# A change to a kernel

A Trainium2 kernel in raw Bass. Each change is traced through the code before it is run; then its result is given, and at the end why.

## The inputs

From the reference program:

~~~python
D_MODEL = 1024
BATCH = 1
SEQ = 256
DEPTH = 1
HEAD_DIM = 64
N_Q_HEADS = 8
N_KV_HEADS = 2
Q_PER_KV = N_Q_HEADS // N_KV_HEADS
ATTN_WIDTH = N_Q_HEADS * HEAD_DIM
KV_WIDTH = N_KV_HEADS * HEAD_DIM
WINDOW = 128
ATT_BLOCK = 128
CHUNK = 128
N_SG_GROUPS = 8
SG_GROUP_DIM = 64
SG_WIDTH = N_SG_GROUPS * SG_GROUP_DIM
SPLIT_SIZES = (ATTN_WIDTH, KV_WIDTH, KV_WIDTH, SG_WIDTH, SG_WIDTH, D_MODEL, D_MODEL)
IN_WIDTH = sum(SPLIT_SIZES)
SPLIT_POINTS = tuple(int(v) for v in np.cumsum(SPLIT_SIZES)[:-1])
N_EXPERTS = 32
TOP_K = 4
D_EXPERT = D_MODEL
SWIGLU_LIMIT = 7.0
SWIGLU_ALPHA = 1.702
MOE_BLOCK = 256
NORM_EPS = 1e-6
kernel_name = 'hybrid_gmlp_swa_sink_moe_block'
_drawn_inputs = setup_inputs
def setup_inputs(seed: int = 0) -> dict:
    key = jax.random.key(seed)
    ks = jax.random.split(key, 28)
    L, D, E, I = DEPTH, D_MODEL, N_EXPERTS, D_EXPERT
    nrm = lambda k, shape, s: jax.random.normal(k, shape, jnp.float32) * s
    gain = lambda k, shape: 1.0 + 0.05 * jax.random.normal(k, shape, jnp.float32)
    return {
        'x': nrm(ks[0], (BATCH, SEQ, D), 1.0),
        'c': nrm(ks[1], (BATCH, D), 1.0),
        'w_mod': nrm(ks[2], (L, D, 6 * D), D ** -0.5),
        'b_mod': nrm(ks[3], (L, 6 * D), 0.02),
        'g_pre_mix': gain(ks[4], (L, D)),
        'g_post_mix': gain(ks[5], (L, D)),
        'w_in': nrm(ks[6], (L, D, IN_WIDTH), D ** -0.5),
        'b_in': nrm(ks[7], (L, IN_WIDTH), 0.02),
        'attn_sinks': nrm(ks[8], (L, N_Q_HEADS), 0.5),
        'sg_ln_g': gain(ks[9], (L, SG_WIDTH)),
        'sg_ln_b': nrm(ks[10], (L, SG_WIDTH), 0.02),
        'sg_w': nrm(ks[11], (L, N_SG_GROUPS, CHUNK, CHUNK), CHUNK ** -0.5),
        'sg_b': gain(ks[12], (L, N_SG_GROUPS, CHUNK)),
        'w_br_attn': nrm(ks[13], (L, ATTN_WIDTH, D), ATTN_WIDTH ** -0.5),
        'w_br_sg': nrm(ks[14], (L, SG_WIDTH, D), SG_WIDTH ** -0.5),
        'w_out': nrm(ks[15], (L, D, D), D ** -0.5),
        'b_out': nrm(ks[16], (L, D), 0.02),
        'g_pre_ffn': gain(ks[17], (L, D)),
        'g_post_ffn': gain(ks[18], (L, D)),
        'w_router': nrm(ks[19], (L, D, E), D ** -0.5),
        'b_router': nrm(ks[20], (L, E), 0.01),
        'w_mlp1': nrm(ks[21], (L, E, D, 2 * I), D ** -0.5),
        'b_mlp1': nrm(ks[22], (L, E, 2 * I), 0.02),
        'w_mlp2': nrm(ks[23], (L, E, I, D), I ** -0.5),
        'b_mlp2': nrm(ks[24], (L, E, D), 0.02),
    }
def setup_inputs(seed=0):
    import zlib
    import numpy as np
    out = dict(_drawn_inputs(seed))
    spreads = {}
    factors = {'b_mlp1': 5.979, 'b_mlp2': 8.0}
    for name, (base, spread) in spreads.items():
        noise = np.random.default_rng([zlib.crc32(name.encode()), seed]).standard_normal(out[name].shape)
        drawn = base * np.exp(spread * noise) if base else spread * noise
        out[name] = __import__('jax').numpy.asarray(drawn.astype(out[name].dtype))
    for name, factor in factors.items():
        out[name] = (out[name] * factor).astype(out[name].dtype)
    return out
~~~

## The kernel

This version passes the check below. Parts that the changes do not touch are left out, as marked.

~~~python
from contextlib import ExitStack
import numpy as np
import concourse.bass as bass
import concourse.mybir as mybir
F32 = mybir.dt.float32
I32 = mybir.dt.int32
ACT = mybir.ActivationFunctionType
ALU = mybir.AluOpType
AX = mybir.AxisListType
P = 128
SEQ, D = 256, 1024
TT = SEQ // P
KT = D // P
HEADS, KV_HEADS, HD = 8, 2, 64
GROUPS, SGW = 8, 512
EXPERTS, TOP_K = 32, 4
BLK = 32
MAX_BLOCKS = SEQ // BLK
HALF = 512
NQ, QW = 4, D // 4
QUARTER = 32
ALPHA, LIMIT, EPS = 1.702, 7.0, 1e-6
SLOTS, PIECE = 6, KT * D
FRONT_SLOTS = 3
FAR = 1.0e30
MASKED = -1.0e30
UNROUTED = 10000.0
MOD_EARLY, IN_PIECES, MOD_LATE = [0, 1], [2, 3, 4, 5], [6, 7, 8, 9]
BR_PIECE, OUT_PIECE, FRONT_PIECES = 10, 11, 12
V_C, V_GPREMIX, V_BQ, V_BK, V_BU, V_BG, V_ROWS = 0, 8, 16, 20, 21, 25, 41
def layer_program(nc, t, out):
    ctx = ExitStack()
    with ctx:
        def sb(name, shape, dt=F32):
            return ctx.enter_context(nc.sbuf_tensor(name, shape, dt))
        def sem(name):
            return ctx.enter_context(nc.semaphore(name))
        W = sb("weight_slots", [P, SLOTS, KT, D])
        h2 = sb("h2", [P, TT, D])
        ident = sb("ident", [P, P])
        slot_iota = sb("slot_iota", [P, SEQ])
# ... lines 42 to 44 left out
        order = sb("order", [P, EXPERTS], I32)
        nblk = sb("nblk", [P, EXPERTS], I32)
# ... lines 47 to 52 left out
        mod_late = sb("mod_late", [P, 2, HALF])
        post_rows = sb("post_rows", [P, 2, HALF])
# ... lines 55 to 63 left out
        def fb(*dims):
            n = int(np.prod(dims))
            a = front[:, place[0]:place[0] + n]
            place[0] += n
            assert place[0] <= FRONT_SLOTS * PIECE, place[0]
            names = [f"d{i}" for i in range(len(dims))]
            return a if len(dims) == 1 else a.rearrange(
                f"p ({' '.join(names)}) -> p {' '.join(names)}",
                **{n: d for n, d in zip(names, dims)})
# ... lines 73 to 106 left out
        def fcols(n):
            fs[0] += n
            assert fs[0] <= 320
            return f_small[:, fs[0] - n:fs[0]]
# ... lines 111 to 115 left out
        sink8 = fcols(HEADS)
# ... lines 117 to 123 left out
        sm = [0]
        def scols(*dims):
            n = int(np.prod(dims))
            sm[0] += n
            assert sm[0] <= 456
            a = small[:, sm[0] - n:sm[0]]
            return a if len(dims) == 1 else a.rearrange("p (a b) -> p a b", a=dims[0])
        bias_router = scols(EXPERTS)
        revidx = scols(EXPERTS)
        padded = scols(TT, EXPERTS + TOP_K)
        largest = scols(TT, 2 * TOP_K)
        chosen = scols(TT, EXPERTS)
        negtop, gsum = scols(TT), scols(TT)
        blocks_f, ends = scols(EXPERTS), scols(MAX_BLOCKS - 1)
        warm = scols(1)
        key, place_f, flip = scols(EXPERTS - 2), scols(EXPERTS - 2), scols(EXPERTS - 2)
        sumsq_f, rstd_f = scols(TT), scols(TT)
        banks = ctx.enter_context(nc.psum_tensor("banks", [P, 8, 512], F32))
        big = banks[:, 4:8, :]
        bigf = big.rearrange("p b n -> p (b n)")
        mod_ps = banks[:, 3, :]
        bank_g, bank_l, bank_y, bank_x = (banks[:, b, 0:QW] for b in range(4))
        turned_g = bank_g
        y_ps = bigf.rearrange("p (t n) -> p t n", t=TT)
        sums = big.rearrange("p q (t n) -> p q t n", t=TT)
        park = nc.dram_tensor("parked", (P, (TT + 1) * D), F32).ap()
# ... lines 150 to 154 left out
        x_in, vecs_in, bmod_in, sgw_in, cols_in = map(sem, (
            "x_in", "vecs_in", "bmod_in", "sgw_in", "cols_in"))
# ... lines 157 to 163 left out
        mod_full, mod_ready = sem("mod_full"), sem("mod_ready")
        mod_evac, modT_full, late_in, lgT_full, lgT_ready = map(sem, (
            "mod_evac", "modT_full", "late_in", "lgT_full", "lgT_ready"))
        hT_dve, hT_act = sem("hT_dve"), sem("hT_act")
        z_full, z_evac = sem("z_full"), sem("z_evac")
# ... lines 169 to 176 left out
        mod_rows_ready, rowb_full, rowb_evac = map(sem, (
            "mod_rows_ready", "rowb_full", "rowb_evac"))
# ... lines 179 to 188 left out
        table_ready, front_done, parked = sem("table_ready"), sem("front_done"), sem("parked")
# ... lines 190 to 199 left out
        def piece(w):
            return w.rearrange("(k p) n -> p k n", p=P)
# ... lines 202 to 205 left out
        w2 = t["w_mlp2"].rearrange("l e (k p) n -> (l e) p k n", p=P)
        x_dram = t["x"].rearrange("b (t p) n -> p (b t) n", p=P)
        out_dram = out.rearrange("b (t p) n -> p (b t) n", p=P)
        IN_W = t["w_in"].shape[2]
        x1_back = W[:, 0, 0:TT, :]
        row_back = W[:, 0, TT, :]
        y_out = W[:, 1, 0:TT, :]
        fsq_scratch = W[:, 1, TT:2 * TT, :]
        sq_scratch = hT.rearrange("p k s -> p (k s)").rearrange("p (t n) -> p t n", t=TT)
        piece_done = [(mod_full, 1), (mod_full, 2), (z_full, 11), (z_full, 17), (z_full, 25),
                      (z_full, 31), (mod_full, 3), (mod_full, 4), (mod_full, 5), (mod_full, 6),
                      (br_full, KT), (y_full, 2 * TT)]
        block = ctx.enter_context(nc.Block())
        @block.sync
        def _(sp):
            for n in range(FRONT_PIECES):
                s = n % FRONT_SLOTS
                if n >= FRONT_SLOTS:
                    sp.wait_ge(*piece_done[n - FRONT_SLOTS])
                if n == 1:
                    sp.wait_ge(early_issued, 1)
                if n in MOD_EARLY:
                    sp.dma_start(W[:, s], w_mod[:, :, n * D:(n + 1) * D]).then_inc(slot_full[s], 16)
                elif n == IN_PIECES[0]:
                    for h in range(2):
                        sp.dma_start(W[:, s, :, h * HALF:(h + 1) * HALF],
                                     w_in[:, :, h * HALF:(h + 1) * HALF]
                                     ).then_inc((slot_full[s], in_rest_full)[h], 16)
                    sp.sem_inc(rest_may_go, 1)
                elif n in IN_PIECES:
                    a = (n - IN_PIECES[0]) * D
                    b = min(a + D, IN_W)
                    sp.dma_start(W[:, s, :, 0:b - a], w_in[:, :, a:b]).then_inc(slot_full[s], 16)
                elif n in MOD_LATE:
                    a = (n - MOD_LATE[0] + 2) * D
                    sp.dma_start(W[:, s], w_mod[:, :, a:a + D]).then_inc(slot_full[s], 16)
                elif n == BR_PIECE:
                    sp.dma_start(W[:, s, 0:4], w_br_attn).then_inc(slot_full[s], 16)
                    sp.dma_start(W[:, s, 4:8], w_br_sg).then_inc(br_sg_full, 16)
                else:
                    sp.dma_start(W[:, s], w_out).then_inc(slot_full[s], 16)
            def load(e, half, value):
                s = 3 * half
                sp.wait_ge(g_full, value)
                sp.dma_start(W[:, s], w1[e, :, :, 0:D]).then_inc(slot_full[s], 16)
                sp.wait_ge(l_full, value)
                sp.dma_start(W[:, s + 1], w1[e, :, :, D:2 * D]).then_inc(slot_full[s + 1], 16)
                sp.wait_ge(res_full, value)
                sp.dma_start(W[:, s + 2], w2[e]).then_inc(slot_full[s + 2], 16)
            sp.wait_ge(*piece_done[FRONT_PIECES - 3])
            sp.dma_start(W[:, 0], w1[0, :, :, 0:D]).then_inc(slot_full[0], 16)
            sp.wait_ge(*piece_done[FRONT_PIECES - 2])
            sp.dma_start(W[:, 1], w1[0, :, :, D:2 * D]).then_inc(slot_full[1], 16)
            sp.wait_ge(merged_ready, KT)
            sp.dma_start(W[:, 3], w1[1, :, :, 0:D]).then_inc(slot_full[3], 16)
            sp.wait_ge(*piece_done[FRONT_PIECES - 1])
            sp.dma_start(W[:, 2], w2[0]).then_inc(slot_full[2], 16)
            sp.wait_ge(x1_ready, TT)
# ... lines 264 to 291 left out
        def _(pool):
# ... lines 293 to 315 left out
            for done in (sel_ready, gsel_ready, bsel_ready):
                pool.sem_inc(done, 1)
            pool.wait_ge(table_ready, 1)
            pool.wait_ge(gates_ready, 1)
            blk = pool.alloc_register("pool_block")
            pool.reg_mov(blk, 1)
            def turns(first, end):
                with pool.Fori(first, end) as i:
# ... lines 324 to 326 left out
                    with pool.Fori(0, n) as c:
# ... lines 328 to 330 left out
                        pool.wait_ge(gsel_ready, prev)
                        pool.sem_inc(pool_waits, 1)
                        for m in range(TT):
                            last = g.tensor_tensor(
# ... lines 335 to 337 left out
                        pool.wait_ge(distance_ready, prev)
                        pool.sem_inc(pool_waits, 1)
                        g.tensor_scalar(sel[:], sel[:], 0.0, None, ALU.is_equal).then_inc(sel_ready, 1)
                        pool.wait_ge(gm_full, prev)
                        pool.wait_ge(sel_ready, this)
                        pool.sem_inc(pool_waits, 1)
                        for m in range(TT):
                            last = g.tensor_tensor(
# ... lines 346 to 349 left out
                        pool.wait_ge(l_full, prev)
                        pool.sem_inc(pool_waits, 1)
                        g.tensor_copy(bsel[:], ident[:, bass.ds(4 * e, 4)].unsqueeze(2)
                                      .to_broadcast([P, 4, BLK])).then_inc(bsel_ready, 1)
                        pool.reg_add(blk, blk, 1)
            turns(0, 2)
# ... lines 356 to 359 left out
            pool.wait_ge(gsel_ready, total)
            pool.sem_inc(pool_waits, 1)
            g.memset(sel[:], 0.0).then_inc(sel_ready, 1)
        @block.scalar
        def _(act):
            s = nc.scalar
            def spread_vector(dst, src, done):
                act.dma_start(dst, src.rearrange("(q n) -> q n", n=QW).unsqueeze(1).to_broadcast(
                    [NQ, QUARTER, QW])).then_inc(done, 16)
            b_in = t["b_in"]
            vec_loads = [
# ... lines 371 to 377 left out
                act.dma_start(x_sb[:, m, :], x_dram[:, m, :]).then_inc(x_in, 16)
            b_mod = t["b_mod"][0]
            for i in range(2):
                spread_vector(mod_early[:, i * QW:(i + 1) * QW], b_mod[i * D:(i + 1) * D], bmod_in)
            act.dma_start(sg_rows, t["sg_w"].rearrange("l g t s -> t (l g) s")).then_inc(sgw_in, 16)
            act.sem_inc(early_issued, 1)
            act.wait_ge(rest_may_go, 1)
            for dst, src in ((bias_v, b_in[:, 640:768]), (bias_vsg, b_in[:, 1280:1792]),
                             (ln_g, t["sg_ln_g"]), (ln_b, t["sg_ln_b"]), (bias_out, t["b_out"]),
                             (bias_router, t["b_router"]), (sink8, t["attn_sinks"])):
                act.dma_start(dst, src.to_broadcast([P, src.shape[1]])).then_inc(cols_in, 16)
            for half in range(2):
                act.dma_start(sg_bias[half * HD:(half + 1) * HD],
                              t["sg_b"].rearrange("l (j h) t -> (l h) j t", h=2)[half:half + 1]
                              .to_broadcast([HD, 4, P])).then_inc(cols_in, 16)
            act.dma_start(wr, t["w_router"][0].rearrange("(k p) e -> p k e", p=P)).then_inc(cols_in, 16)
            act.dma_start(b2_sb, t["b_mlp2"][0]).then_inc(cols_in, 16)
            act.dma_start(b1q[:], t["b_mlp1"].rearrange("l e (n c) -> (l e n) c", c=HALF)
                          ).then_inc(cols_in, 16)
            for i in range(4):
                spread_vector(mod_late[:, i // 2, (i % 2) * QW:(i % 2 + 1) * QW],
# ... lines 399 to 402 left out
            act.wait_ge(warm_ready, 1)
            act.wait_ge(z_full, 1)
            s.copy(vecT[:, 0:V_ROWS], banks[:, 0, 0:V_ROWS]).then_inc(z_evac, 1)
            act.wait_ge(z_evac, 1)
# ... lines 407 to 411 left out
            def root(n, dst):
                act.wait_ge(root_in, n + 1)
                s.activation(dst, dst, ACT.Sqrt).then_inc(root_out, 1)
            root(0, rstd)
            act.wait_ge(modT_full, 1)
            for i in range(2):
                last = s.copy(modT[:, KT * i:KT * (i + 1)].rearrange("p (q j) -> p j q", j=2),
                              mod_ps[:, QW * i:QW * (i + 1)].rearrange(
                                  "p (j q n) -> p j q n", j=2, q=NQ)[:, :, :, 0])
            last.then_inc(mod_ready, 1)
            act.wait_ge(xnT_full, 1)
            act.wait_ge(mod_ready, 2)
            for k in range(KT // 2, KT):
                last = s.activation(hT[:, k, :], bigf[:, k * SEQ:(k + 1) * SEQ], ACT.Identity,
                                    bias=modT[:, k:k + 1], scale=A1[:, k:k + 1])
            last.then_inc(hT_act, 1)
            for half in range(2):
                act.wait_ge(z_full, 2 + half)
                s.copy(wT[:, 4 * half:4 * half + 4, :],
                       banks[:, 1 + half, :].rearrange("p (g t) -> p g t", g=4)
                       ).then_inc(z_evac, 1)
            def z_tile(r, dst, width, func, bias):
                act.wait_ge(z_full, r + 1)
                src = banks[:, r % 3, 0:width]
                if bias is None:
                    s.copy(dst, src).then_inc(z_evac, 1)
                else:
                    s.activation(dst, src, func, bias=bias).then_inc(z_evac, 1)
            def gate_tile(j):
                z_tile(15 + j, gate_sig[:, j, :], SEQ, ACT.Sigmoid, vecT[:, V_BG + j:V_BG + j + 1])
            def exps(b, L):
                act.wait_ge(negm_ready, 2 * b + 1)
                for h in range(HEADS):
                    last = s.activation(L[:, h, :], L[:, h, :], ACT.Exp, scale=0.125,
                                        bias=negm[:, b, h:h + 1], accum_out=den[:, b, h:h + 1])
                last.then_inc(probs_exp, 1)
                act.wait_ge(negm_ready, 2 * b + 2)
                s.activation(sinkp[:, b, :], sinkp[:, b, :], ACT.Exp).then_inc(sink_exp, 1)
# ... lines 450 to 477 left out
            for i in range(2):
                act.wait_ge(rowb_full, i + 1)
                act.wait_ge(ysg_ready, 1)
                for j, r in enumerate(((0, 2), (1, 3))[i]):
                    s.copy(rows[:, r, :].rearrange("p (q n) -> p q n", q=NQ),
                           big[:, :, j * QW:(j + 1) * QW]).then_inc(rowb_evac, 1)
            for m in range(TT):
                act.wait_ge(y_biased, 2 * m + 2)
# ... lines 486 to 504 left out
            for done in (xg_evac, xgT_ready, sig_ready, actT_ready):
                act.sem_inc(done, 1)
            act.wait_ge(table_ready, 1)
            blk = act.alloc_register("act_block")
            act.reg_mov(blk, 1)
            def gathered(count, read):
                act.wait_ge(gather_full, count)
                act.wait_ge(xturn_full, read)
                s.copy(xg_rows, bank_x).then_inc(xg_evac, 1)
                act.wait_ge(xturn_full, count)
                act.wait_ge(l_full, read)
                s.copy(xgT, bank_y).then_inc(xgT_ready, 1)
# ... lines 517 to 551 left out
        def _(dve):
            v = nc.vector
            steps = [0]
            def link(ins):
                steps[0] += 1
                ins.then_inc(dve_step, 1)
                dve.wait_ge(dve_step, steps[0])
            roots = [0]
            def rstd_of(dst, sq, n):
                link(v.tensor_scalar(dst, sq, 1.0 / n, EPS, ALU.mult, ALU.add))
                v.reciprocal(dst, dst).then_inc(root_in, 1)
                roots[0] += 1
                dve.wait_ge(root_out, roots[0])
# ... lines 565 to 570 left out
            for m in range(TT):
                v.tensor_scalar(xn[:, m, :], x_sb[:, m, :], rstd[:, m:m + 1], None,
                                ALU.mult).then_inc(xn_ready, 1)
            dve.wait_ge(mod_full, 2)
            dve.wait_ge(bmod_in, 16 * 2)
            v.tensor_tensor(mod_early, mod_early, mod_ps, ALU.add).then_inc(mod_evac, 1)
            dve.wait_ge(mod_ready, 1)
            v.scalar_tensor_tensor(out=A1, in0=modT[:, 8:16], scalar=1.0,
                                   in1=vecT[:, V_GPREMIX:V_GPREMIX + KT],
                                   op0=ALU.add, op1=ALU.mult).then_inc(mod_ready, 1)
            dve.wait_ge(mod_ready, 2)
            dve.wait_ge(xnT_full, 1)
            for k in range(KT // 2):
                last = v.tensor_scalar(hT[:, k, :], bigf[:, k * SEQ:(k + 1) * SEQ], A1[:, k:k + 1],
                                       modT[:, k:k + 1], ALU.mult, ALU.add)
            last.then_inc(hT_dve, 1)
            dve.wait_ge(cols_in, 16 * 12)
            link(v.tensor_scalar(sink8, sink8, 8.0, None, ALU.mult))
            dve.wait_ge(z_evac, 9)
            v.tensor_tensor(v_tok, v_tok, bias_v.unsqueeze(1).to_broadcast([P, TT, P]),
                            ALU.add).then_inc(v_ready, 1)
            def logits(b, L, src, dist_b):
                dve.wait_ge(scores_full, b + 1)
                for h in range(HEADS):
                    slope = 2.0 ** (-8.0 * (h + 1) / HEADS)
                    last = v.scalar_tensor_tensor(out=L[:, h, :], in0=dist_b, scalar=-8.0 * slope,
                                                  in1=src[:, (h % 2) * 4 + h // 2, :], op0=ALU.mult, op1=ALU.add)
                last.then_inc(logits_ready, 1)
                dve.wait_ge(logits_ready, b + 1)
                link(v.tensor_reduce(mx[:, b, :], L, AX.X, ALU.max))
                link(v.tensor_tensor(mx[:, b, :], mx[:, b, :], sink8, ALU.max))
                v.tensor_scalar(negm[:, b, :], mx[:, b, :], -0.125, None,
                                ALU.mult).then_inc(negm_ready, 1)
                dve.wait_ge(negm_ready, 2 * b + 1)
                v.scalar_tensor_tensor(out=sinkp[:, b, :], in0=sink8, scalar=0.125,
                                       in1=negm[:, b, :], op0=ALU.mult,
                                       op1=ALU.add).then_inc(negm_ready, 1)
            def probs(b, L, width):
                dve.wait_ge(probs_exp, b + 1)
                dve.wait_ge(sink_exp, b + 1)
                link(v.tensor_tensor(den[:, b, :], den[:, b, :], sinkp[:, b, :], ALU.add))
                link(v.reciprocal(den[:, b, :], den[:, b, :]))
                v.tensor_tensor(L, L, den[:, b, :].unsqueeze(2).to_broadcast([P, HEADS, width]),
                                ALU.mult).then_inc(probs_ready, 1)
            dve.wait_ge(consts_ready, 4)
            v.tensor_scalar(ends, slot_iota[:, 1:MAX_BLOCKS], float(BLK), 0.5, ALU.mult, ALU.add)
            logits(0, L1, bigf.rearrange("p (h k) -> p h k", h=HEADS), dist)
            dve.wait_ge(z_evac, 15)
            for m in range(TT):
                v.tensor_tensor(v_sg[:, m, :], v_sg[:, m, :], bias_vsg,
                                ALU.add).then_inc(vsg_biased, 1)
            logits(1, L0, bigf[:, 0:1024].rearrange("p (h k) -> p h k", h=HEADS), dist[:, P:2 * P])
            for m in range(TT):
                dve.wait_ge(vsg_gelu, m + 1)
                link(v.bn_stats(stats[:, m, :], v_sg[:, m, :]))
                link(v.bn_aggr(mv[:, m, :], stats[:, m, :]))
            rstd_of(ln_rstd, mv[:, :, 1], 1)
            for m in range(TT):
                link(v.tensor_scalar(v_sg[:, m, :], v_sg[:, m, :], mv[:, m, 0:1],
                                     ln_rstd[:, m:m + 1], ALU.subtract, ALU.mult))
                link(v.tensor_tensor(v_sg[:, m, :], v_sg[:, m, :], ln_g, ALU.mult))
                v.tensor_tensor(v_sg[:, m, :], v_sg[:, m, :], ln_b, ALU.add).then_inc(vsg_ready, 1)
            probs(0, L1, 2 * P)
            probs(1, L0, P)
            dve.wait_ge(late_in, 16 * 7)
            dve.wait_ge(mod_full, 4)
            link(v.tensor_tensor(mod_late[:, 0, :], mod_late[:, 0, :], mod_ps, ALU.add))
            dve.sem_inc(mod_evac, 1)
            v.tensor_tensor(mod_late[:, 0, 0:QW], mod_late[:, 0, 0:QW], post_rows[:, 0, 0:QW],
                            ALU.mult).then_inc(mod_rows_ready, 1)
            dve.wait_ge(mix_full, 1)
            link(v.tensor_tensor(
                ysgT.rearrange("p j (b q) -> p j b q", b=2),
                bigf[:, 0:1024].rearrange("p (j b q) -> p j b q", j=4, b=2),
                sg_bias.unsqueeze(2).to_broadcast([P, 4, 2, P]), ALU.add))
            v.tensor_tensor(ysgT, ysgT, uT, ALU.mult).then_inc(ysg_ready, 1)
            dve.wait_ge(mod_full, 6)
            link(v.tensor_tensor(mod_late[:, 1, :], mod_late[:, 1, :], mod_ps, ALU.add))
            v.scalar_tensor_tensor(out=mod_late[:, 1, 0:QW], in0=mod_late[:, 1, 0:QW], scalar=1.0,
                                   in1=post_rows[:, 1, 0:QW], op0=ALU.add, op1=ALU.mult)
            v.tensor_tensor(mod_late[:, 1, QW:2 * QW], mod_late[:, 1, QW:2 * QW],
                            post_rows[:, 1, QW:2 * QW], ALU.mult).then_inc(mod_rows_ready, 1)
            for n in range(KT):
                dve.wait_ge(br_full, n + 1)
                if n:
                    dve.wait_ge(merged_ready, n)
                src = banks[:, n % 3, :]
                v.tensor_tensor(mT[:, n, :], src[:, 0:SEQ], gate_sig[:, n, :],
                                ALU.mult).then_inc(dve_step, 1)
                v.tensor_tensor(branch, src[:, SEQ:2 * SEQ], gate_sig[:, 8 + n, :],
                                ALU.mult).then_inc(dve_step, 1)
# ... lines 662 to 696 left out
            link(last)
            v.tensor_scalar(negtop, largest[:, :, TOP_K], -1.0, None, ALU.mult).then_inc(negtop_ready, 1)
            dve.wait_ge(gexp_ready, 1)
            for m in range(TT):
                last = v.match_replace(padded[:, m, :], largest[:, m, :], padded[:, m, :], MASKED)
            link(last)
            v.tensor_scalar(chosen, lg, MASKED, None, ALU.is_equal).then_inc(chosen_ready, 1)
            dve.wait_ge(chosen_ready, 1)
            v.memset(y_sb, 0.0).then_inc(res_ready, 1)
# ... lines 706 to 716 left out
            full_blocks = post_rows[:].rearrange("p i n -> p (i n)")[:, 0:EXPERTS * (MAX_BLOCKS - 1)
                                                                     ].rearrange("p (e j) -> p e j", e=EXPERTS)
            over = [P, EXPERTS, MAX_BLOCKS - 1]
            link(v.tensor_tensor(full_blocks, pos_ps[:, 2, :].unsqueeze(2).to_broadcast(over),
                                 ends.unsqueeze(1).to_broadcast(over), ALU.is_gt))
            link(v.tensor_reduce(blocks_f, full_blocks, AX.X, ALU.add))
            link(v.tensor_scalar(blocks_f, blocks_f, 1.0, None, ALU.add))
            link(v.scalar_tensor_tensor(out=key, in0=pos_ps[:, 2, 2:EXPERTS], scalar=float(EXPERTS),
                                        in1=revidx[:, 2:EXPERTS], op0=ALU.mult, op1=ALU.add))
            R = EXPERTS - 2
            square = [P, R, R]
            grid = post_rows[:].rearrange("p i n -> p (i n)")[:, 0:R * R].rearrange(
                "p (a b) -> p a b", a=R)
            link(v.tensor_tensor(grid, key.unsqueeze(1).to_broadcast(square),
                                 key.unsqueeze(2).to_broadcast(square), ALU.is_gt))
            link(v.tensor_reduce(place_f, grid, AX.X, ALU.add))
            link(v.tensor_scalar(flip, place_f, -4.0, 2.0 * R - 5.0, ALU.mult, ALU.add))
            link(v.scalar_tensor_tensor(out=flip, in0=place_f, scalar=R / 2 - 1.5, in1=flip,
                                        op0=ALU.is_gt, op1=ALU.mult))
            link(v.scalar_tensor_tensor(out=place_f, in0=place_f, scalar=2.0, in1=flip,
                                        op0=ALU.mult, op1=ALU.add))
            v.tensor_copy(nblk[:, 0:2], blocks_f[:, 0:2])
            v.tensor_copy(order[:, 0:2], slot_iota[:, 0:2]).then_inc(table_ready, 1)
            link(v.tensor_scalar(place_f, place_f, 2.0, 0.0, ALU.add, ALU.max))
            for table, values in ((order, slot_iota[:, 2:EXPERTS]), (nblk, blocks_f[:, 2:EXPERTS])):
                link(v.tensor_tensor(grid, slot_iota[:, 0:R].unsqueeze(2).to_broadcast(square),
                                     place_f.unsqueeze(1).to_broadcast(square), ALU.is_equal))
                link(v.tensor_tensor(grid, grid, values.unsqueeze(1).to_broadcast(square),
                                     ALU.mult))
                link(v.tensor_reduce(key, grid, AX.X, ALU.add))
                link(v.tensor_copy(table[:, 2:EXPERTS], key))
            dve.sem_inc(order_ready, 1)
            for done in (g_ready, l_ready, gl_ready, act_ready):
                dve.sem_inc(done, 1)
            blk = dve.alloc_register("dve_block")
            dve.reg_mov(blk, 1)
            def turns(first, end):
                with dve.Fori(first, end) as i:
                    n = dve.value_load(nblk[0:1, bass.ds(i, 1)], min_val=1, max_val=MAX_BLOCKS)
                    with dve.Fori(0, n) as _c:
                        prev = dve.snap(blk)
                        this = dve.snap(prev + 1)
                        dve.wait_ge(g_full, this)
                        v.tensor_scalar(gbuf, bank_g, LIMIT, None, ALU.min).then_inc(g_ready, 1)
                        dve.wait_ge(l_full, this)
                        dve.wait_ge(act_ready, prev)
                        v.tensor_scalar(lbuf, bank_l, LIMIT, -LIMIT, ALU.min,
                                        ALU.max).then_inc(l_ready, 1)
                        dve.wait_ge(l_ready, this)
                        dve.wait_ge(g_ready, this)
# ... lines 767 to 786 left out
        def _(pe):
            mm, tr = nc.tensor.matmul, nc.tensor.transpose
            def piece_in(n):
                pe.wait_ge(slot_full[n % FRONT_SLOTS], 16 * (n // FRONT_SLOTS + 1))
                return W[:, n % FRONT_SLOTS]
            pe.wait_ge(consts_ready, 1)
            pe.wait_ge(vecs_in, 16 * 6)
            tr(banks[:, 0, 0:V_ROWS], vec_rows[0:V_ROWS, :],
               ident[0:V_ROWS, 0:V_ROWS]).then_inc(z_full, 1)
            def modulation(i, n):
                w = piece_in(n)
                at = (i % 2) * QW
                for k in range(KT):
                    for q in range(NQ):
                        last = mm(mod_ps[q * QUARTER:(q + 1) * QUARTER, at:at + QW],
                                  cact[:, k:k + 1].to_broadcast([P, QUARTER]),
                                  w[:, k, q * QW:(q + 1) * QW], start=(k == 0),
                                  stop=(k == KT - 1))
                last.then_inc(mod_full, 1)
            pe.wait_ge(cact_ready, 1)
            modulation(0, MOD_EARLY[0])
# ... lines 808 to 813 left out
            modulation(1, MOD_EARLY[1])
            pe.wait_ge(mod_evac, 1)
            for j in range(4):
                last = tr(mod_ps[:, j * P:(j + 1) * P], mod_early[:, j * P:(j + 1) * P], ident[:])
            last.then_inc(modT_full, 1)
            pe.wait_ge(sgw_in, 16)
            for half in range(2):
                for g in range(4):
                    last = tr(banks[:, 1 + half, g * P:(g + 1) * P],
                              sg_rows[:, 4 * half + g, :], ident[:])
                last.then_inc(z_full, 1)
            pe.wait_ge(hT_dve, 1)
            pe.wait_ge(hT_act, 1)
            def z_bank(r):
                pe.wait_ge(z_evac, r - 2)
                return banks[:, r % 3, :]
            def z_transposed(r, w, cols):
                b = z_bank(r)
                for k in range(KT):
                    last = mm(b[:, 0:SEQ], w[:, k, cols], hT[:, k, :], start=(k == 0),
                              stop=(k == KT - 1))
                last.then_inc(z_full, 1)
            w = piece_in(IN_PIECES[0])
            for j in range(4):
# ... lines 838 to 841 left out
            for m in range(TT):
                for k in range(KT):
                    last = mm(b[:, m * P:(m + 1) * P], hT[:, k, m * P:(m + 1) * P],
                              w[:, k, 640:768], start=(k == 0), stop=(k == KT - 1))
            last.then_inc(z_full, 1)
            for j in range(2):
                z_transposed(9 + j, w, slice(768 + j * P, 768 + (j + 1) * P))
            def scores(b, width):
                pe.wait_ge(z_evac, 8)
                pe.wait_ge(k_swapped, 1)
                q = slice(P, 2 * P) if b == 0 else slice(0, P)
                for h in range(HEADS):
                    part = slice((h % 2) * HD, (h % 2 + 1) * HD)
                    keys = kT if h % 2 == h // 4 else kT_swapped
                    at = ((h % 2) * 4 + h // 2) * width
                    last = mm(bigf[:, at:at + width], qT[part, h // 2, q],
                              keys[part, 0:width], start=True, stop=True)
                last.then_inc(scores_full, 1)
            scores(0, 2 * P)
            w = piece_in(IN_PIECES[1])
            for j in range(2):
                z_transposed(11 + j, w, slice(j * P, (j + 1) * P))
            for m in range(TT):
                b = z_bank(13 + m)
                for k in range(KT):
                    last = mm(b, hT[:, k, m * P:(m + 1) * P], w[:, k, 256:768], start=(k == 0),
                              stop=(k == KT - 1))
                last.then_inc(z_full, 1)
            for j in range(2):
                z_transposed(15 + j, w, slice(768 + j * P, 768 + (j + 1) * P))
            pe.wait_ge(logits_ready, 1)
            scores(1, P)
            w = piece_in(IN_PIECES[2])
            for j in range(8):
                z_transposed(17 + j, w, slice(j * P, (j + 1) * P))
            w = piece_in(IN_PIECES[3])
            for j in range(6):
                z_transposed(25 + j, w, slice(j * P, (j + 1) * P))
            pe.wait_ge(probs_ready, 2)
            tiles = [L0[:, h, :] for h in range(HEADS)] + [
                L1[:, h, kb * P:(kb + 1) * P] for h in range(HEADS) for kb in range(2)]
            for r in range(3):
                if r == 0:
                    pe.wait_ge(logits_ready, 2)
                if r == 2:
                    pe.wait_ge(pT_evac, 1)
                b = 1024 * (r % 2)
                for i in range(8):
                    last = tr(bigf[:, b + i * P:b + (i + 1) * P], tiles[8 * r + i], ident[:])
                last.then_inc(pT_full, 1)
                if r == 1:
                    pe.wait_ge(mod_ready, 1)
                    modulation(2, MOD_LATE[0])
            modulation(3, MOD_LATE[1])
            pe.wait_ge(v_ready, 1)
            pe.wait_ge(pT_evac, 3)
            for h in range(HEADS):
                vh = slice((h // 4) * HD, (h // 4 + 1) * HD)
                rows_h = slice((h % 2) * HD, (h % 2 + 1) * HD)
                at = 1024 + (h // 2) * SEQ
                mm(bigf[rows_h, at:at + P], v_tok[:, 0, vh], pT[:, h, :], start=True, stop=True)
                for kb in range(2):
                    last = mm(bigf[rows_h, at + P:at + 2 * P], v_tok[:, kb, vh],
                              pT[:, 8 + 2 * h + kb, :], start=(kb == 0), stop=(kb == 1))
            last.then_inc(att_full, 1)
            pe.wait_ge(vsg_ready, TT)
            pe.wait_ge(masked_w, 1)
            for g in range(GROUPS):
                rows_g = slice((g % 2) * HD, (g % 2 + 1) * HD)
                for m in range(TT):
                    at = (g // 2) * SEQ + m * P
                    last = mm(bigf[rows_g, at:at + P], v_sg[:, m, g * HD:(g + 1) * HD], wT[:, g, :],
                              start=True, stop=True)
            last.then_inc(mix_full, 1)
            pe.wait_ge(mod_evac, 2)
            modulation(4, MOD_LATE[2])
            def spread_over_partitions(i):
                pe.wait_ge(mod_rows_ready, i + 1)
                for q in range(NQ):
                    row = slice(q * QUARTER, q * QUARTER + 1)
                    last = mm(big[:, q, :], ones[row, :], mod_late[row, i, :], start=True, stop=True)
                last.then_inc(rowb_full, 1)
            pe.wait_ge(att_evac, 1)
            pe.wait_ge(ysg_ready, 1)
            spread_over_partitions(0)
            modulation(5, MOD_LATE[3])
            w = piece_in(BR_PIECE)
            pe.wait_ge(br_sg_full, 16)
            pe.wait_ge(z_evac, 31)
            for n in range(KT):
                if n >= 3:
                    pe.wait_ge(merged_ready, n - 2)
                if n == 2:
                    pe.wait_ge(rowb_evac, 2)
                    spread_over_partitions(1)
# ... lines 937 to 972 left out
            E = EXPERTS
# ... lines 974 to 984 left out
            def open_sums(quarters):
                for q in quarters:
                    for m in range(TT):
                        last = mm(sums[:, q, m, :], gT[:, m, :], b2_sb[:, q * QW:(q + 1) * QW],
                                  start=(m == 0), stop=False, skip_group_check=True)
                return last
            open_sums((0, 1))
            for done in (xturn_full, gm_full, g_full, l_full, aturn_full, res_full, combined,
                         gather_full):
                pe.sem_inc(done, 1)
            pe.wait_ge(table_ready, 1)
            blk = pe.alloc_register("pe_block")
            pe.reg_mov(blk, 1)
            part = [slice(q * BLK, (q + 1) * BLK) for q in range(NQ)]
            cols = [slice(q * QW, (q + 1) * QW) for q in range(NQ)]
            def gather():
                for m in range(TT):
                    for q in range(NQ):
                        last = mm(bank_x[part[q], :], sel[:, m, :], h2[:, m, cols[q]],
                                  start=(m == 0), stop=(m == TT - 1))
                last.then_inc(gather_full, 1)
            def combine(stop):
                for m in range(TT):
                    for q in range(NQ):
                        last = mm(sums[:, q, m, :], gm[part[q], m, :], y_sb[part[q], :],
                                  start=False, stop=stop, skip_group_check=True)
                last.then_inc(combined, 1)
            def turn(bank, rows_sb, full):
                for j in range(2):
                    last = tr(bank[:, j * P:(j + 1) * P], rows_sb[:, j * P:(j + 1) * P], ident[:])
                last.then_inc(full, 1)
            def layer(bank, w, turned, bias_row, full):
                if bias_row is not None:
                    for q in range(NQ):
                        mm(bank[part[q], :], bsel[:, bias_row + q // 2, :],
                           b1q[:, (q % 2) * QW:(q % 2 + 1) * QW], start=True, stop=False)
                for k in range(KT):
                    at = (k % 2) * P + (k // 2) * BLK
                    for q in range(NQ):
                        last = mm(bank[part[q], :], turned[:, at:at + BLK], w[:, k, cols[q]],
                                  start=(bias_row is None and k == 0), stop=(k == KT - 1))
                last.then_inc(full, 1)
            def expert_block(base, full):
                prev = pe.snap(blk)
                this = pe.snap(prev + 1)
# ... lines 1030 to 1032 left out
                pe.wait_ge(xgT_ready, this)
                pe.wait_ge(slot_full[base], full)
                layer(bank_g, W[:, base], xgT, 0, g_full)
                pe.wait_ge(sel_ready, following)
                gather()
                pe.wait_ge(actT_ready, prev)
                pe.wait_ge(slot_full[base + 1], full)
                layer(bank_l, W[:, base + 1], xgT, 2, l_full)
                pe.wait_ge(res_ready, prev)
# ... lines 1042 to 1053 left out
                pe.wait_ge(xgT_ready, following)
                pe.wait_ge(slot_full[base + 2], full)
                layer(bank_y, W[:, base + 2], actT, None, res_full)
                pe.reg_add(blk, blk, 1)
# ... lines 1058 to 1064 left out
            def turns(i):
                for half in range(2):
                    n = pe.value_load(nblk[0:1, bass.ds(2 * i + half, 1)], min_val=1,
                                      max_val=MAX_BLOCKS)
                    first = FRONT_PIECES // FRONT_SLOTS + 1 if half == 0 else 1
                    full = pe.snap(16 * i + 16 * first)
                    with pe.Fori(0, n) as _c:
                        expert_block(3 * half, full)
# ... lines 1073 to 1080 left out
_INS = ["x", "c", "w_mod", "b_mod", "g_pre_mix", "g_post_mix", "w_in", "b_in", "attn_sinks",
        "sg_ln_g", "sg_ln_b", "sg_w", "sg_b", "w_br_attn", "w_br_sg", "w_out", "b_out",
        "g_pre_ffn", "g_post_ffn", "w_router", "b_router", "w_mlp1", "b_mlp1", "w_mlp2", "b_mlp2"]
def kernel(**inputs):
    import concourse.bacc as bacc
    from concourse.bass_utils import run_bass_kernel_spmd
    nc = bacc.Bacc("TRN2", target_bir_lowering=False, num_devices=1, dynamic_dma_scratch_size=64)
    arrays, t = {}, {}
    for name in _INS:
        a = np.ascontiguousarray(inputs[name])
        arrays[name] = a
        t[name] = nc.dram_tensor(name, a.shape, F32, kind="ExternalInput").ap()
    out = nc.dram_tensor("out", (1, SEQ, D), F32, kind="ExternalOutput").ap()
    layer_program(nc, t, out)
    r = run_bass_kernel_spmd(nc, [arrays], core_ids=[0])
    return r.results[0]["out"]
~~~

## The check

Each version is built for the chip and then run in the instruction-level simulator with its race detector on. The run must end, and the outputs must be finite and agree with the reference within bounds. A version can fail by a data race, a semaphore race, a deadlock, NaN or inf, wrong values, a read of memory that it has not written, or a refusal by the build. The simulator fills memory that was never written with NaN and refuses most reads of bytes that still belong to an earlier tile.

## Change 1, to the kernel above

~~~diff
--- before.py
+++ after.py
@@ -25,9 +25,14 @@
 FAR = 1.0e30
 MASKED = -1.0e30
 UNROUTED = 10000.0
-MOD_EARLY, IN_PIECES, MOD_LATE = [0, 1], [2, 3, 4, 5], [6, 7, 8, 9]
+MOD_EARLY, IN_PIECES, MOD_LATE = [0, 1], [2, 4, 6, 8], [3, 5, 7, 9]
 BR_PIECE, OUT_PIECE, FRONT_PIECES = 10, 11, 12
 V_C, V_GPREMIX, V_BQ, V_BK, V_BU, V_BG, V_ROWS = 0, 8, 16, 20, 21, 25, 41
+RANKS = EXPERTS - 2
+FULL_RANKS = [(7 * k + 6) % (RANKS // 2) for k in range(RANKS // 2)]
+EMPTY_RANKS = list(range(RANKS - 1, RANKS // 2 - 1, -1))
+RANK_OF_TURN = [EMPTY_RANKS[0]] + [r for full, empty in zip(FULL_RANKS, EMPTY_RANKS[1:] + [None])
+                                   for r in (full, empty) if r is not None]
 def layer_program(nc, t, out):
     ctx = ExitStack()
     with ctx:
@@ -136,7 +141,7 @@
         negtop, gsum = scols(TT), scols(TT)
         blocks_f, ends = scols(EXPERTS), scols(MAX_BLOCKS - 1)
         warm = scols(1)
-        key, place_f, flip = scols(EXPERTS - 2), scols(EXPERTS - 2), scols(EXPERTS - 2)
+        key, rank, turn_rank = scols(RANKS), scols(RANKS), scols(RANKS)
         sumsq_f, rstd_f = scols(TT), scols(TT)
         banks = ctx.enter_context(nc.psum_tensor("banks", [P, 8, 512], F32))
         big = banks[:, 4:8, :]
@@ -212,8 +217,8 @@
         y_out = W[:, 1, 0:TT, :]
         fsq_scratch = W[:, 1, TT:2 * TT, :]
         sq_scratch = hT.rearrange("p k s -> p (k s)").rearrange("p (t n) -> p t n", t=TT)
-        piece_done = [(mod_full, 1), (mod_full, 2), (z_full, 11), (z_full, 17), (z_full, 25),
-                      (z_full, 31), (mod_full, 3), (mod_full, 4), (mod_full, 5), (mod_full, 6),
+        piece_done = [(mod_full, 1), (mod_full, 2), (z_full, 11), (mod_full, 3), (z_full, 17),
+                      (mod_full, 4), (z_full, 25), (mod_full, 5), (z_full, 31), (mod_full, 6),
                       (br_full, KT), (y_full, 2 * TT)]
         block = ctx.enter_context(nc.Block())
         @block.sync
@@ -233,11 +238,11 @@
                                      ).then_inc((slot_full[s], in_rest_full)[h], 16)
                     sp.sem_inc(rest_may_go, 1)
                 elif n in IN_PIECES:
-                    a = (n - IN_PIECES[0]) * D
+                    a = IN_PIECES.index(n) * D
                     b = min(a + D, IN_W)
                     sp.dma_start(W[:, s, :, 0:b - a], w_in[:, :, a:b]).then_inc(slot_full[s], 16)
                 elif n in MOD_LATE:
-                    a = (n - MOD_LATE[0] + 2) * D
+                    a = (MOD_LATE.index(n) + 2) * D
                     sp.dma_start(W[:, s], w_mod[:, :, a:a + D]).then_inc(slot_full[s], 16)
                 elif n == BR_PIECE:
                     sp.dma_start(W[:, s, 0:4], w_br_attn).then_inc(slot_full[s], 16)
@@ -384,7 +389,7 @@
             act.wait_ge(rest_may_go, 1)
             for dst, src in ((bias_v, b_in[:, 640:768]), (bias_vsg, b_in[:, 1280:1792]),
                              (ln_g, t["sg_ln_g"]), (ln_b, t["sg_ln_b"]), (bias_out, t["b_out"]),
-                             (bias_router, t["b_router"]), (sink8, t["attn_sinks"])):
+                             (bias_router, t["b_router"]), (turn_rank, t["rank_of_turn"]), (sink8, t["attn_sinks"])):
                 act.dma_start(dst, src.to_broadcast([P, src.shape[1]])).then_inc(cols_in, 16)
             for half in range(2):
                 act.dma_start(sg_bias[half * HD:(half + 1) * HD],
@@ -584,7 +589,7 @@
                 last = v.tensor_scalar(hT[:, k, :], bigf[:, k * SEQ:(k + 1) * SEQ], A1[:, k:k + 1],
                                        modT[:, k:k + 1], ALU.mult, ALU.add)
             last.then_inc(hT_dve, 1)
-            dve.wait_ge(cols_in, 16 * 12)
+            dve.wait_ge(cols_in, 16 * 13)
             link(v.tensor_scalar(sink8, sink8, 8.0, None, ALU.mult))
             dve.wait_ge(z_evac, 9)
             v.tensor_tensor(v_tok, v_tok, bias_v.unsqueeze(1).to_broadcast([P, TT, P]),
@@ -620,6 +625,12 @@
                 v.tensor_tensor(v_sg[:, m, :], v_sg[:, m, :], bias_vsg,
                                 ALU.add).then_inc(vsg_biased, 1)
             logits(1, L0, bigf[:, 0:1024].rearrange("p (h k) -> p h k", h=HEADS), dist[:, P:2 * P])
+            dve.wait_ge(late_in, 16 * 7)
+            dve.wait_ge(mod_full, 4)
+            link(v.tensor_tensor(mod_late[:, 0, :], mod_late[:, 0, :], mod_ps, ALU.add))
+            dve.sem_inc(mod_evac, 1)
+            v.tensor_tensor(mod_late[:, 0, 0:QW], mod_late[:, 0, 0:QW], post_rows[:, 0, 0:QW],
+                            ALU.mult).then_inc(mod_rows_ready, 1)
             for m in range(TT):
                 dve.wait_ge(vsg_gelu, m + 1)
                 link(v.bn_stats(stats[:, m, :], v_sg[:, m, :]))
@@ -632,24 +643,18 @@
                 v.tensor_tensor(v_sg[:, m, :], v_sg[:, m, :], ln_b, ALU.add).then_inc(vsg_ready, 1)
             probs(0, L1, 2 * P)
             probs(1, L0, P)
-            dve.wait_ge(late_in, 16 * 7)
-            dve.wait_ge(mod_full, 4)
-            link(v.tensor_tensor(mod_late[:, 0, :], mod_late[:, 0, :], mod_ps, ALU.add))
-            dve.sem_inc(mod_evac, 1)
-            v.tensor_tensor(mod_late[:, 0, 0:QW], mod_late[:, 0, 0:QW], post_rows[:, 0, 0:QW],
-                            ALU.mult).then_inc(mod_rows_ready, 1)
+            dve.wait_ge(mod_full, 6)
+            link(v.tensor_tensor(mod_late[:, 1, :], mod_late[:, 1, :], mod_ps, ALU.add))
+            v.scalar_tensor_tensor(out=mod_late[:, 1, 0:QW], in0=mod_late[:, 1, 0:QW], scalar=1.0,
+                                   in1=post_rows[:, 1, 0:QW], op0=ALU.add, op1=ALU.mult)
+            v.tensor_tensor(mod_late[:, 1, QW:2 * QW], mod_late[:, 1, QW:2 * QW],
+                            post_rows[:, 1, QW:2 * QW], ALU.mult).then_inc(mod_rows_ready, 1)
             dve.wait_ge(mix_full, 1)
             link(v.tensor_tensor(
                 ysgT.rearrange("p j (b q) -> p j b q", b=2),
                 bigf[:, 0:1024].rearrange("p (j b q) -> p j b q", j=4, b=2),
                 sg_bias.unsqueeze(2).to_broadcast([P, 4, 2, P]), ALU.add))
             v.tensor_tensor(ysgT, ysgT, uT, ALU.mult).then_inc(ysg_ready, 1)
-            dve.wait_ge(mod_full, 6)
-            link(v.tensor_tensor(mod_late[:, 1, :], mod_late[:, 1, :], mod_ps, ALU.add))
-            v.scalar_tensor_tensor(out=mod_late[:, 1, 0:QW], in0=mod_late[:, 1, 0:QW], scalar=1.0,
-                                   in1=post_rows[:, 1, 0:QW], op0=ALU.add, op1=ALU.mult)
-            v.tensor_tensor(mod_late[:, 1, QW:2 * QW], mod_late[:, 1, QW:2 * QW],
-                            post_rows[:, 1, QW:2 * QW], ALU.mult).then_inc(mod_rows_ready, 1)
             for n in range(KT):
                 dve.wait_ge(br_full, n + 1)
                 if n:
@@ -723,24 +728,16 @@
             link(v.tensor_scalar(blocks_f, blocks_f, 1.0, None, ALU.add))
             link(v.scalar_tensor_tensor(out=key, in0=pos_ps[:, 2, 2:EXPERTS], scalar=float(EXPERTS),
                                         in1=revidx[:, 2:EXPERTS], op0=ALU.mult, op1=ALU.add))
-            R = EXPERTS - 2
+            R = RANKS
             square = [P, R, R]
             grid = post_rows[:].rearrange("p i n -> p (i n)")[:, 0:R * R].rearrange(
                 "p (a b) -> p a b", a=R)
             link(v.tensor_tensor(grid, key.unsqueeze(1).to_broadcast(square),
                                  key.unsqueeze(2).to_broadcast(square), ALU.is_gt))
-            link(v.tensor_reduce(place_f, grid, AX.X, ALU.add))
-            link(v.tensor_scalar(flip, place_f, -4.0, 2.0 * R - 5.0, ALU.mult, ALU.add))
-            link(v.scalar_tensor_tensor(out=flip, in0=place_f, scalar=R / 2 - 1.5, in1=flip,
-                                        op0=ALU.is_gt, op1=ALU.mult))
-            link(v.scalar_tensor_tensor(out=place_f, in0=place_f, scalar=2.0, in1=flip,
-                                        op0=ALU.mult, op1=ALU.add))
-            v.tensor_copy(nblk[:, 0:2], blocks_f[:, 0:2])
-            v.tensor_copy(order[:, 0:2], slot_iota[:, 0:2]).then_inc(table_ready, 1)
-            link(v.tensor_scalar(place_f, place_f, 2.0, 0.0, ALU.add, ALU.max))
+            link(v.tensor_reduce(rank, grid, AX.X, ALU.add))
             for table, values in ((order, slot_iota[:, 2:EXPERTS]), (nblk, blocks_f[:, 2:EXPERTS])):
                 link(v.tensor_tensor(grid, slot_iota[:, 0:R].unsqueeze(2).to_broadcast(square),
-                                     place_f.unsqueeze(1).to_broadcast(square), ALU.is_equal))
+                                     rank.unsqueeze(1).to_broadcast(square), ALU.is_equal))
                 link(v.tensor_tensor(grid, grid, values.unsqueeze(1).to_broadcast(square),
                                      ALU.mult))
                 link(v.tensor_reduce(key, grid, AX.X, ALU.add))
@@ -858,6 +855,8 @@
                               keys[part, 0:width], start=True, stop=True)
                 last.then_inc(scores_full, 1)
             scores(0, 2 * P)
+            pe.wait_ge(mod_ready, 1)
+            modulation(2, MOD_LATE[0])
             w = piece_in(IN_PIECES[1])
             for j in range(2):
                 z_transposed(11 + j, w, slice(j * P, (j + 1) * P))
@@ -871,12 +870,16 @@
                 z_transposed(15 + j, w, slice(768 + j * P, 768 + (j + 1) * P))
             pe.wait_ge(logits_ready, 1)
             scores(1, P)
+            modulation(3, MOD_LATE[1])
             w = piece_in(IN_PIECES[2])
             for j in range(8):
                 z_transposed(17 + j, w, slice(j * P, (j + 1) * P))
+            pe.wait_ge(mod_evac, 2)
+            modulation(4, MOD_LATE[2])
             w = piece_in(IN_PIECES[3])
             for j in range(6):
                 z_transposed(25 + j, w, slice(j * P, (j + 1) * P))
+            modulation(5, MOD_LATE[3])
             pe.wait_ge(probs_ready, 2)
             tiles = [L0[:, h, :] for h in range(HEADS)] + [
                 L1[:, h, kb * P:(kb + 1) * P] for h in range(HEADS) for kb in range(2)]
@@ -889,10 +892,6 @@
                 for i in range(8):
                     last = tr(bigf[:, b + i * P:b + (i + 1) * P], tiles[8 * r + i], ident[:])
                 last.then_inc(pT_full, 1)
-                if r == 1:
-                    pe.wait_ge(mod_ready, 1)
-                    modulation(2, MOD_LATE[0])
-            modulation(3, MOD_LATE[1])
             pe.wait_ge(v_ready, 1)
             pe.wait_ge(pT_evac, 3)
             for h in range(HEADS):
@@ -913,8 +912,6 @@
                     last = mm(bigf[rows_g, at:at + P], v_sg[:, m, g * HD:(g + 1) * HD], wT[:, g, :],
                               start=True, stop=True)
             last.then_inc(mix_full, 1)
-            pe.wait_ge(mod_evac, 2)
-            modulation(4, MOD_LATE[2])
             def spread_over_partitions(i):
                 pe.wait_ge(mod_rows_ready, i + 1)
                 for q in range(NQ):
@@ -924,7 +921,6 @@
             pe.wait_ge(att_evac, 1)
             pe.wait_ge(ysg_ready, 1)
             spread_over_partitions(0)
-            modulation(5, MOD_LATE[3])
             w = piece_in(BR_PIECE)
             pe.wait_ge(br_sg_full, 16)
             pe.wait_ge(z_evac, 31)
@@ -1090,6 +1086,8 @@
         a = np.ascontiguousarray(inputs[name])
         arrays[name] = a
         t[name] = nc.dram_tensor(name, a.shape, F32, kind="ExternalInput").ap()
+    arrays["rank_of_turn"] = np.array([RANK_OF_TURN], dtype=np.float32)
+    t["rank_of_turn"] = nc.dram_tensor("rank_of_turn", (1, RANKS), F32, kind="ExternalInput").ap()
     out = nc.dram_tensor("out", (1, SEQ, D), F32, kind="ExternalOutput").ap()
     layer_program(nc, t, out)
     r = run_bass_kernel_spmd(nc, [arrays], core_ids=[0])
~~~

### Trace

1. The hunks, in order.
- Constants: `IN_PIECES` becomes [2, 4, 6, 8] and `MOD_LATE` [3, 5, 7, 9]. `RANKS`, `FULL_RANKS`, `EMPTY_RANKS` and `RANK_OF_TURN` are new.
- `small` columns: `key, rank, turn_rank` replace `key, place_f, flip`.
- `piece_done`: entries 3 to 8 are reordered.
- sync: column offsets come from `.index(n)`.
- scalar: one more `cols_in` DMA, into `turn_rank`.
- vector: `cols_in` wait 16 * 13; both `mod_late` blocks move earlier.
- vector tables: the `place_f`/`flip` arithmetic goes, as do the copies into `nblk[:, 0:2]` and `order[:, 0:2]`, with the `table_ready` increment; `rank` replaces `place_f`.
- tensor: modulations 2 to 5 move between the z pieces, with their waits.
- host: the `rank_of_turn` array and DRAM input.

2. Do the constants have the declared shape? RANKS = 30. `FULL_RANKS` has 15 entries, `EMPTY_RANKS` runs from 29 to 15, also 15. `RANK_OF_TURN` has 1 + 15 + 14 = 30 entries, which is the (1, 30) of the DRAM tensor. Three 30-column buffers replace three of 30, so `small` does not grow.

3. `cols_in`: the tuple now has 8 loads, then 2 for `sg_bias`, then `wr`, `b2_sb` and `b1q`. 8 + 2 + 3 = 13, matching `dve.wait_ge(cols_in, 16 * 13)`. The full count of all the DMAs is awaited, which the Trainium skill page on DMA requires for landed data. `turn_rank` is written over 128 partitions and no printed line reads it.

4. Slots. Use order on the tensor engine is mod 0, mod 1, in 2, mod 3, in 4, mod 5, in 6, mod 7, in 8, mod 9, br 10, ascending. Do the reuse waits name the right consumer?
- n=3, slot 0: mod_full 1. n=4, slot 1: mod_full 2. n=5, slot 2: z_full 11, reached after r=10 of piece 2.
- n=6, slot 0: mod_full 3, from `modulation(2, MOD_LATE[0])`, which read piece 3.
- n=7, slot 1: z_full 17, reached after r=16, piece 4. n=8, slot 2: mod_full 4, piece 5.
- n=9, slot 0: z_full 25 (r=24). n=10, slot 1: mod_full 5. n=11, slot 2: z_full 31 (r=30).
- After the loop, W[:, 0] is loaded on piece_done[9] = mod_full 6, and piece 9 is in slot 0.
Every overwrite has its reader named.

5. Columns. Piece 8 has index 3, a=3072, b=min(4096, 3840)=3840. Piece 3 has index 0 and a=2048 of `w_mod`; piece 9 has a=5120 up to 6144. Each z consumer takes the same columns as before.

6. Bank 3 holds `mod_ps`. Can modulation 2 overwrite the early values? `pe.wait_ge(mod_ready, 1)` stands before it, and that increment sits on the scalar copy into `modT`. Modulation 3 writes columns 256 to 511 after modulation 2 has finished its group. The PSUM page says that a start clears bits but not data, so columns 0 to 255 survive. The vector engine reads the bank only after mod_full 4. Modulation 4 waits on `mod_evac` 2, and `dve.sem_inc(mod_evac, 1)` follows a `link` wait on the reading add. Modulation 5 follows, and the second read waits on mod_full 6. The z tiles use banks 0 to 2 and the scores use 4 to 7.

7. Is there a cycle in the front? The vector engine's early block comes after `logits(1, ...)` and wants mod_full 4. The tensor engine reaches that after `scores(1, P)`, which wants only logits_ready 1 beyond what `scores(0, 2 * P)` already waited for, and piece 5, loaded on z_full 11. `late_in` comes from scalar DMAs issued early; part of their lines is left out. Modulation 4 then wants `mod_evac` 2, which that block supplies without needing any z tile past 16. Modulation 5 precedes `pe.wait_ge(probs_ready, 2)`, and the vector engine's mod_full 6 wait follows `probs(1, L0, P)`. No circle shows. Some scalar lines between the exps and the gelu are left out.

8. `mod_late` rows: row 0 signals mod_rows_ready 1 and row 1 signals 2, in that order on one engine. `spread_over_partitions(0)` waits for 1 and reads row 0; call 1 waits for 2 and reads row 1. The move keeps both meanings, and the linked add still precedes each multiply.

9. Ranks. `grid[a, b] = key[b] > key[a]`, and the sum over b gives the rank of a, 0 to 29. The `order` pass compares `slot_iota[:, 0:30]` with `rank` and writes `table[:, 2:EXPERTS]`; position 2 + r receives the expert of rank r. `turn_rank` is not applied, so the order is plain. A permutation still visits every expert once, and `nblk` is permuted alike. `key` is overwritten only after `rank` has been reduced from it. This part gives no wrong value in itself.

10. What did the removed copies carry? Before, `v.tensor_copy(order[:, 0:2], slot_iota[:, 0:2]).then_inc(table_ready, 1)` both filled entries 0 and 1 and raised `table_ready`. The waits remain: `pool.wait_ge(table_ready, 1)`, `act.wait_ge(table_ready, 1)` and `pe.wait_ge(table_ready, 1)`. After the change the printed increments near there are `dve.sem_inc(order_ready, 1)` and those for `g_ready, l_ready, gl_ready, act_ready`. The pre-increment tuples on the other engines do not name `table_ready` either. No printed line now raises it, so it stays at 0.

11. Followed forward: the tensor engine issues `open_sums((0, 1))`, raises `g_full` and the rest to 1, then stops at `table_ready`. GpSimd and scalar stop at the same wait. The vector engine has no such wait. It enters `turns`, reads `nblk[0:1, i]`, and with blk = 1 waits `dve.wait_ge(g_full, this)` for 2, which only an expert block of the tensor engine can give. All are stuck.

12. A second fault on the same path: only `table[:, 2:EXPERTS]` is written, so `nblk[:, 0:2]` and `order[:, 0:2]` have no printed writer. If the vector engine's turns begin at 0 (its calls are left out; GpSimd shows `turns(0, 2)`), its `value_load` meets unwritten bytes before the stall is noticed. Whether an integer load of the fill pattern is refused or merely gives an odd trip count is not settled by the printed lines. Either way the next step is the unanswerable `g_full` wait.

13. Weighing. The front reordering closes on counts and slots. The lost `table_ready` increment stops three engines on every schedule. The unwritten entries 0 and 1 are the rival, as the load could be reported first. The forecast is a hang, with a read of unwritten memory as the second possibility.

Verdict before the run: it deadlocks (chance of passing: 3 in 100).

### Result

The version read memory that it had not written, or went out of bounds.

~~~text
RuntimeError: Attempt to read data for sbuf tensor nblk (id: 14) accessed memory that's uninitialized
~~~

## Trying a fix

Step 12 found this fault: the message's uninitialized `nblk` is its unwritten `nblk[:, 0:2]`. Restoring the two copies and the `table_ready` increment cures it, with step 10's hang. Step 9's unused `turn_rank` is mended too, since the change meant it to set the order.

~~~diff
--- before.py
+++ after.py
@@ -736,6 +736,8 @@
                                  key.unsqueeze(2).to_broadcast(square), ALU.is_gt))
             link(v.tensor_reduce(rank, grid, AX.X, ALU.add))
+            v.tensor_copy(nblk[:, 0:2], blocks_f[:, 0:2])
+            v.tensor_copy(order[:, 0:2], slot_iota[:, 0:2]).then_inc(table_ready, 1)
             for table, values in ((order, slot_iota[:, 2:EXPERTS]), (nblk, blocks_f[:, 2:EXPERTS])):
-                link(v.tensor_tensor(grid, slot_iota[:, 0:R].unsqueeze(2).to_broadcast(square),
+                link(v.tensor_tensor(grid, turn_rank.unsqueeze(2).to_broadcast(square),
                                      rank.unsqueeze(1).to_broadcast(square), ALU.is_equal))
                 link(v.tensor_tensor(grid, grid, values.unsqueeze(1).to_broadcast(square),
~~~

Entries 0 and 1 are written before `table_ready` rises, as in the passing kernel, and the linked table operations precede the vector engine's own loads. `turn_rank` has landed by the `cols_in` wait for 16 * 13 and names ranks 0 to 29 once each, so both tables stay permutations. No buffer grows. The remaining risk is a fault in left-out lines or in the expert loop, which the failing run never finished; that weighs little. Chance of passing: 88 in 100.

The patched version passed the check.

The run confirms that the patched version ends with values within bounds; it was not run on a chip. The patch cures the fault, since the vector engine again writes entries 0 and 1 before its turns load them. Of the change it takes back only the removal of the two copies and of the increment. The `turn_rank` hunk is not proven: no run tested it alone, and step 9 counts the plain order as valid too.

## Why change 1 failed

The check's own rule decides: a read of memory never written can fail the version, and the message shows that this read of `nblk` did. Before the change, the vector engine made both copies and then waited, through `link`, on later operations of its own before its `turns`, so it needed no wait for `table_ready`. That the reader was its load at entry 0 is likely; its calls are left out. A chip would be harmed too (not run): a leftover trip count, and three engines waiting for ever.

The trace in hindsight. Steps 12 and 13 went wrong. Step 12 found the unwritten entries, but said the load's refusal "is not settled by the printed lines" and that "Either way the next step is the unanswerable `g_full` wait". The statement of the check already makes a read of unwritten memory a failure, and such a refusal ends the run, so no next step exists.

Step 13 then ranked the hang first because it is certain on every schedule. It did not compare the moments: in `turns` the `value_load` stands before the inner `Fori` and its waits, and no printed vector line waits for `table_ready`. A hang is reported only once nothing can move. Step 11 had the same order in hand, "reads `nblk[0:1, i]`", and passed over it as harmless; its "All are stuck" was not reached, since the run ended at a read of `nblk`.

The lost increment in step 10 is real but second. The slot, column and semaphore counts of steps 3 to 5 hold on recount.

To carry over. When a removed line both writes data and raises a semaphore, look for the engine that reads the data without waiting on that semaphore: unless something else blocks that engine first, its read of unwritten bytes is met before the stall of the waiting engines is declared.
